# A change to a kernel

A Trainium2 kernel in raw Bass. Each change is traced through the code before it is run; then its result is given, and at the end why.

## The inputs

From the reference program:

~~~python
D_MODEL = 1024
BATCH = 1
SEQ = 128
DEPTH = 1
DEC_BATCH = 1
DEC_SEQ = 1024
PAST_LEN = 128
GRID_W = 64
ML_HEADS = 4
ML_DK = 128
ML_DV = 128
ML_WIDTH = ML_HEADS * ML_DV
HG_HEADS = 4
HG_DK = 128
HG_DV = 128
HG_WIDTH = HG_HEADS * HG_DV
AT_HEADS = 8
AT_KV_HEADS = 2
AT_GROUP = AT_HEADS // AT_KV_HEADS
AT_HD = 64
AT_WIDTH = AT_HEADS * AT_HD
N_BRANCH = 3
BRANCH_W = ML_WIDTH
FFN_HIDDEN = -(-8 * D_MODEL // (3 * 256)) * 256
CHUNK = 64
Q_BLOCK = 128
ROPE_THETA = 10000.0
EPS = 1e-6
IN_SIZES = (ML_HEADS * ML_DK, ML_HEADS * ML_DK, ML_WIDTH, ML_WIDTH, 2 * 2 * ML_HEADS,
            HG_HEADS * HG_DK, 2 * HG_HEADS * HG_DK, HG_WIDTH, HG_WIDTH,
            AT_HEADS * AT_HD, AT_KV_HEADS * AT_HD, AT_KV_HEADS * AT_HD, N_BRANCH * D_MODEL)
IN_COLS = 2 * ML_HEADS * ML_DK + 2 * ML_WIDTH + 4 * ML_HEADS + 3 * HG_HEADS * HG_DK + 2 * HG_WIDTH + (AT_HEADS + 2 * AT_KV_HEADS) * AT_HD + N_BRANCH * D_MODEL
~~~

The reference program's inputs, by name, type and shape:

~~~text
x_prompt: float32 [1, 128, 1024]
x_sample: float32 [1, 1024, 1024]
c: float32 [1, 1024]
cache_k: float32 [1, 1, 128, 2, 64]
cache_v: float32 [1, 1, 128, 2, 64]
state_ml_C: float32 [1, 1, 2, 4, 128, 128]
state_ml_n: float32 [1, 1, 2, 4, 128]
state_ml_m: float32 [1, 1, 2, 4]
state_hg_S: float32 [1, 1, 2, 4, 128, 128]
c_ctx: float32 [1024]
w_ada: float32 [1, 1024, 6144]
b_ada: float32 [1, 6144]
norm1_g: float32 [1, 1024]
norm2_g: float32 [1, 1024]
w_in: float32 [1, 1024, 8464]
ml_gate_b: float32 [1, 2, 2, 4]
ml_norm_g: float32 [1, 512]
hg_lb_logits: float32 [1, 2, 512]
hg_norm_g: float32 [1, 512]
q_norm_g: float32 [1, 64]
k_norm_g: float32 [1, 64]
w_branch: float32 [1, 3, 512, 1024]
w_out: float32 [1, 1024, 1024]
w_ffn_in: float32 [1, 1024, 5632]
w_ffn_out: float32 [1, 2816, 1024]
final_g: float32 [1024]
~~~

## The kernel

This version passes the check below. Parts that the changes do not touch are left out, as marked.

~~~python
from contextlib import ExitStack
import concourse.bass as bass
import numpy as np
from concourse import mybir
F32 = mybir.dt.float32
F32R = mybir.dt.float32r
I32 = mybir.dt.int32
BF16 = mybir.dt.bfloat16
ALU = mybir.AluOpType
ACT = mybir.ActivationFunctionType
AX = mybir.AxisListType
P = 128
D = 1024
KD = D // P
CTX, LAT = 128, 1024
T = CTX + LAT
NT = T // P
TH = T // 3
HEADS = 4
DK = 128
AH, KV, HD = 8, 2, 64
# ... lines 22 to 28 left out
UNIT = KD * HALF
# ... lines 30 to 37 left out
GR = 32 + 4
# ... lines 39 to 41 left out
def three_passes(pe, out, lhs, rhs, first, last):
    for n, (a, b) in enumerate(HL):
        mm = pe.matmul(out, lhs[a], rhs[b], start=first and n == 0, stop=last and n == 2)
    return mm
class Core:
    pass
class Phase:
# ... lines 49 to 56 left out
    def sb(self, name, shape, dt=F32):
        return self.stack.enter_context(self.nc.sbuf_tensor(f"{self.tag}_{name}", shape, dt))
    def sem(self, name):
        handle = self.nc.alloc_semaphore(f"{self.tag}_{name}")
        self.sems.append(handle)
        return handle
# ... lines 63 to 66 left out
        self.eng, self.sem, self.n = eng, sem, 0
# ... lines 68 to 80 left out
def ada_rows(pe, g, bank, w):
    for k in range(KD):
        r = slice(32 * (k % 4), 32 * (k % 4) + 32)
        mm = pe.matmul(g.ps[r, bank, :], g.sc[:, k, :], w[:, k, :], start=k < 4, stop=k >= KD - 4)
    return mm
def ada_turn(pe, g, cols, b, row):
# ... lines 87 to 100 stand in the diff
    WK = WL + 16
    NR = 2
    GROUPS = ((0, 1), (1, 4), (5, 4))
    fill, xt = g.fill, g.xt
    with Phase(nc, "prj") as ph:
        fst = [ph.sb(f"fst{i}", [P, T]) for i in range(2)]
        gi, gf, cum, m, keep = (g.scratch[0:GR, n * T:n * T + T] for n in range(5))
# ... lines 108 to 114 stand in the diff
        mg = ph.sb("mg", [P, NT, 2, GR])
        rows = ph.sb("rows", [80, P])
        sig = ph.sb("sig", [P, 16])
        ss, ms, rstd, half = (ph.sb(n, [P, NT]) for n in ("ss", "ms", "rstd", "half"))
        grow = g.grow
# ... lines 120 to 126 stand in the diff
        ada_in = [ph.sem(f"ada_in{i}") for i in range(4)]
# ... lines 128 to 134 stand in the diff
        t_out = [ph.sem(f"t_out{i}") for i in range(6)]
        f_out = [ph.sem(f"f_out{i}") for i in range(2)]
        dve, gin, cleared, kept, mg_done = (ph.sem(n) for n in ("dve", "gin", "cleared", "kept", "mg_done"))
        g_mm, g_taken, absd, lns, gout = (ph.sem(n) for n in ("g_mm", "g_taken", "absd", "lns", "gout"))
# ... lines 139 to 141 left out
        VCOL, COLS, ROWS = ps[:, 7, 0:80], ps[:, 6, 0:32], (4, 5)
        TB = NTB + 1
        NB = TB + NFQ
        UW, UA = {}, {}
        BLOCKS = {3: (0, 1, 2), 4: (3, 4, 5), 5: (6, 7)}
        kinds = []
        for b in range(NB):
            if b < TB:
                UW[b] = (len(kinds), len(kinds) + 1)
                kinds += ["w", "w"]
            else:
                UW[b] = (len(kinds),)
# ... lines 154 to 157 left out
        w_count = lambda u: kinds[:u + 1].count("w")
        a_count = lambda u: kinds[:u + 1].count("a")
        blk_width = lambda b: WK if b == 0 else 512
        def w_source(b, s):
            if b == 0:
                return io["w_tok_last"][:, s * 4 * WK:(s + 1) * 4 * WK]
# ... lines 164 to 166 left out
        def _(sp):
            def load(u, src, width):
                if u >= NR:
                    if kinds[u - NR] == "w":
                        sp.wait_ge(lo_done, w_count(u - NR))
# ... lines 172 to 174 left out
            def weights(b):
                for s, u in enumerate(UW[b]):
# ... lines 177 to 182 left out
                n = src.shape[0] // P
                sp.dma_start(rows[at:at + n, :], src.rearrange("(r c) -> r c", c=P)).then_inc(rows_in, 16)
                at += n
            xs_src = lambda lo, n: io["x_sample"][P * lo - P:P * (lo + n) - P, :].rearrange("(t p) d -> p t d", p=P)
# ... lines 187 to 198 stand in the diff
            for b in range(1, NB):
                if b == 3:
                    sp.wait_ge(turned, 24)
                    for q in range(4):
                        lo = (2048, 5120)[q // 2] + 512 * (q % 2)
                        for r in range(2):
                            sp.dma_start(brow[32 * q + r:32 * q + r + 1, :], io["b_ada"][lo:lo + 512].rearrange("(a n) -> a n", a=1)).then_inc(brow_in, 16)
                weights(b)
                for a in BLOCKS.get(b, ()):
                    for s, u in enumerate(UA[a]):
                        load(u, io["w_ada"][4 + a][:, 4 * s:4 * s + 4, :].rearrange("p k n -> p (k n)"), UNIT)
                if b == 5:
# ... lines 211 to 221 left out
                    with nc.allow_non_contiguous_dma(reason="a few small columns"):
# ... lines 223 to 232 left out
        def _(gp):
            gp.memset(g.ident[:], 0.0).then_inc(pool, 1)
            gp.memset(half[:], -0.5).then_inc(pool, 1)
            gp.wait_ge(pool, 1)
            gp.affine_select(out=g.ident[:], in_=g.ident[:], compare_op=ALU.not_equal, fill=1.0,
                             base=0, pattern=[[-1, P]], channel_multiplier=1).then_inc(ident_done, 1)
            gp.memset(g.sc[:], 0.0).then_inc(sc_clear, 1)
            gp.memset(mg[:], 0.0).then_inc(cleared, 1)
            for n, (t0, nt) in enumerate(GROUPS):
                gp.wait_ge(squared, t0 + nt)
# ... lines 243 to 249 stand in the diff
            gp.memset(keep[32:GR, P - 1:T:P], 0.0).then_inc(kept, 1)
        @block.tensor
        def _(pe):
            def turn(n):
                gi_, k = n // KD, n % KD
# ... lines 255 to 278 stand in the diff
                                      [x[b % 2][:, k * width:k * width + width] for x in w], k == 0, k == KD - 1)
                mm.then_inc(t_mm, 1)
                if i == NT - 1:
                    pe.sem_inc(blk_done, 1)
            def gate_turn(j):
                if j == 0:
                    pe.wait_ge(mg_done, 2 * NT)
                    pe.wait_ge(t_ev, NT)
                if j >= 2:
                    pe.wait_ge(g_taken, j - 1)
                for t in range(3):
                    mm = pe.transpose(ps[0:GR, 6 + j % 2, t * P:t * P + P], mg[:, 3 * (j // 2) + t, j % 2, :], g.ident[:])
                mm.then_inc(g_mm, 1)
            def product(a, s):
# ... lines 293 to 299 left out
                for k in range(4):
                    r = slice(32 * k, 32 * k + 32)
                    mm = pe.matmul(ps[r, 7, :], g.sc[:, 4 * s + k, :], raw[u % NR][:, 512 * k:512 * k + 512], start=s == 0, stop=s == 1)
                mm.then_inc(ada_used, 1)
            def gather(a):
                pe.wait_ge(arow_done, a + 1)
                if a < 4:
                    ada_turn(pe, g, COLS, a, arow).then_inc(turn_mm, 1)
                else:
                    pe.wait_ge(col_done, 1)
                    q = 32 * (a - 4)
                    pe.matmul(ps[q:q + 2, 6, :], g.sel[:], arow, start=True, stop=True).then_inc(sum_mm, 1)
            pe.wait_ge(ident_done, 1)
            pe.wait_ge(rows_in, 80)
# ... lines 314 to 340 stand in the diff
                    gate_turn(i - 1)
                    gate_turn(i)
            for i in range(NT):
                tile(2, i)
# ... lines 345 to 353 left out
            for b in range(TB, NB):
                f = b - TB
                pe.wait_ge(lo_done, w_count(UW[b][-1]))
                if f == 0:
                    pe.wait_ge(t_ev, NT * TB)
                for c in range(2):
                    if f:
                        pe.wait_ge(f_ev, 2 * f + c - 1)
                    for t in range(3):
                        for k in range(KD):
                            mm = three_passes(pe, ps[:, 3 * c + t, 0:TH], [x[b % 2][:, k * HALF + c * P:k * HALF + c * P + P] for x in w],
                                              [x[:, k, t * TH:t * TH + TH] for x in g.h], k == 0, k == KD - 1)
                    mm.then_inc(f_mm, 1)
                pe.sem_inc(blk_done, 1)
            pe.wait_ge(sum_done, 4)
            fill.multiply(pe, 1)
        @block.scalar
        def _(act):
            def square(i):
# ... lines 373 to 384 stand in the diff
                    act.wait_ge(blk_done, b - 1)
                for s, u in enumerate(UW[b]):
                    act.wait_ge(raw_in[u % NR], 16 * (u // NR + 1))
                    act.activation(w[0][b % 2][:, width * s:width * s + width], raw[u % NR][:, 0:width], ACT.Copy).then_inc(hi_done, 1)
            FN = (ACT.Copy, ACT.Copy, ACT.Sigmoid, ACT.Copy, ACT.Silu, ACT.Copy)
# ... lines 390 to 396 stand in the diff
                    act.wait_ge(t_out[slot], 16 * (n // 6))
                if b == 0:
                    act.wait_ge(cleared, 1)
                    for d in range(2):
                        act.activation(mg[:, i, :, 32 * d:32 * d + HEADS],
                                       ps[:, bank, WL + 8 * d:WL + 8 * d + 8].rearrange("p (y h) -> p y h", y=2), ACT.Copy
                                       ).then_inc(mg_done, 1)
                act.activation(tst[slot][:, 0:width], ps[:, bank, 0:width], FN[b]).then_inc(t_ev, 1)
                act.wait_ge(t_ev, n + 1)
                act.dma_start(g.tok_dram[i * P:(i + 1) * P, col:col + width], tst[slot][:, 0:width]).then_inc(t_out[slot], 16)
            act.wait_ge(vcol_done, 1)
            act.activation(sig[:], g.vcol[:, 64:80], ACT.Sigmoid).then_inc(sig_done, 1)
            for i in range(5):
# ... lines 410 to 429 stand in the diff
                    hi(b + 1)
                for i in range(NT):
                    put_tok(b, i)
                    if b in BLOCKS and i == 4:
                        hi(b + 1)
                    if b == 1 and i == 7:
                        act.wait_ge(absd, 1)
                        act.activation(cum, cum, ACT.Exp, scale=-1.0).then_inc(lns, 1)
                        act.wait_ge(lns, 1)
                        act.activation(cum, cum, ACT.Ln, bias=1.0).then_inc(lns, 1)
            for b in range(TB, NB):
                f = b - TB
                if b + 1 < NB:
                    hi(b + 1)
# ... lines 444 to 459 left out
        def _(v):
            link = Chain(v, dve)
            def lo(b):
                width = 4 * blk_width(b)
                for s, u in enumerate(UW[b]):
                    at = slice(width * s, width * s + width)
                    v.wait_ge(hi_done, w_count(u))
                    v.tensor_tensor(w[1][b % 2][:, at], raw[u % NR][:, 0:width], w[0][b % 2][:, at].bitcast(F32),
                                    ALU.subtract).then_inc(lo_done, 1)
            def scale(n):
                t0, nt = GROUPS[n]
# ... lines 471 to 483 stand in the diff
                    v.wait_ge(turn_mm, a)
                elif a:
                    v.wait_ge(sum_mm, a - 4)
                v.tensor_copy(arow, ps[:, 7, :]).then_inc(arow_done, 1)
# ... lines 488 to 492 left out
            def gates():
                for j in range(6):
                    ty, at = j % 2, slice(j // 2 * TH, j // 2 * TH + TH)
                    v.wait_ge(g_mm, j + 1)
                    v.tensor_scalar((gi, gf)[ty][:, at], ps[0:GR, 6 + ty, 0:TH], bias[:, ty:ty + 1], None, ALU.add).then_inc(g_taken, 1)
# ... lines 498 to 503 left out
                link(v.tensor_tensor(gf, m, cum, ALU.subtract))
                v.wait_ge(kept, 3)
                for d in range(2):
                    at = slice(32 * d, 32 * d + HEADS)
                    def run(x, lo, hi):
# ... lines 509 to 518 left out
                tiles = lambda x: x[:].rearrange("h (n p) -> h n p", p=P)
                wide = lambda x: x[:].unsqueeze(2).broadcast_to([GR, NT, P])
                v.tensor_tensor(u[:], cum, m, ALU.subtract).then_inc(row_u, 1)
                v.tensor_tensor(a[:], gi, cum, ALU.subtract).then_inc(row_a, 1)
# ... lines 523 to 525 left out
                v.tensor_tensor(tiles(ws), tiles(u), wide(mp), ALU.add).then_inc(row_ws, 1)
                v.wait_ge(row_a, 1)
                v.tensor_tensor(tiles(wk), tiles(a), wide(ue), ALU.add).then_inc(row_wk, 1)
# ... lines 529 to 533 left out
            v.tensor_reduce(g.sel[:], g.ident[:].rearrange("p (j c) -> p c j", c=32)[:, 0:2, :], AX.X, ALU.add).then_inc(sel_done, 1)
            v.wait_ge(vcol_mm, 1)
            v.tensor_copy(g.vcol[:], VCOL).then_inc(vcol_done, 1)
# ... lines 537 to 539 left out
            v.tensor_tensor(g.sc[:, :, 0:2].rearrange("p k v -> p v k"), g.vcol[:, 64:80].rearrange("p (v k) -> p v k", v=2),
                            sig[:].rearrange("p (v k) -> p v k", v=2), ALU.mult).then_inc(sc_done, 1)
            def mod_row(b):
                if b >= 2:
                    v.wait_ge(col_mm, b - 1)
                v.wait_ge(row_mm, b + 1)
                v.tensor_copy(tst[b % 2], ps[:, ROWS[b % 2], :]).then_inc(row_done, 1)
            scale(0)
            scale(1)
# ... lines 549 to 562 stand in the diff
            gates()
            lo(3)
            for b in range(3, NB):
                for a in BLOCKS.get(b, ()):
                    copy_rows(a)
                    if a == 3:
                        v.wait_ge(turn_mm, 4)
                        columns(v, link, g, COLS, 1, col_done)
                if b + 1 < NB:
                    lo(b + 1)
# ... lines 573 to 578 left out
class Fill:
    def __init__(self, nc, hs, g, rows):
        sb = lambda name, shape, dt=F32: hs.enter_context(nc.sbuf_tensor(f"fill_{name}", shape, dt))
        with nc.sbuf_tensor("fill_rows", [98, 512], F32) as g.grow:
            pass
        third = sb("st2", [P, 512])
        with nc.sbuf_tensor("fill_xt", [P, NT, D], F32) as g.xt:
            pass
        with nc.sbuf_tensor("fill_scratch", [P, 6 * KD * P + 2 * TH], F32) as g.scratch:
            pass
        self.raw = [sb(f"raw{i}", [P, KD, P]) for i in range(2)]
        self.w = [[sb(f"w{n}{i}", [P, KD, P], F32R) for i in range(2)] for n in ("hi", "lo")]
        self.stage = [sb(f"st{i}", [P, TH])[:] for i in range(2)] + [third[:, 0:TH]]
        self.sems = []
        def sem(name):
            self.sems.append(nc.alloc_semaphore(f"fill_{name}"))
            return self.sems[-1]
        self.raw_in = [sem(f"raw_in{i}") for i in range(2)]
        self.out = [sem(f"out{i}") for i in range(3)]
        self.hi, self.lo, self.mm, self.ev = (sem(n) for n in ("hi", "lo", "mm", "ev"))
        self.g, self.rows, self.count = g, rows, len(rows)
        self.tiles = self.count + 2
        self.at = {"PE": 0, "ACT": 0, "DVE": 0, "SP": 0}
        self.pending = None
    def _next(self, who, n, most):
        lo = self.at[who]
        self.at[who] = min(lo + n, most)
        return range(lo, self.at[who])
    def bank(self, u):
        return 6 + u % 2 if u < FILL_ALONE else 7
    def load(self, sp, n):
        for j in self._next("SP", n, self.tiles):
            if j >= 2:
                sp.wait_ge(self.lo, j - 1)
            src = self.g.io["w_fill"][j].rearrange("p (k n) -> p k n", k=KD)
            sp.dma_start(self.raw[j % 2][:], src).then_inc(self.raw_in[j % 2], 16)
    def high(self, act, j):
# ... lines 616 to 619 left out
        act.activation(self.w[0][s][:], self.raw[s][:], ACT.Copy).then_inc(self.hi, 1)
    def low(self, v, j):
        s = j % 2
        v.wait_ge(self.hi, j + 1)
        v.tensor_tensor(self.w[1][s][:], self.raw[s][:], self.w[0][s][:].bitcast(F32), ALU.subtract).then_inc(self.lo, 1)
    def half(self, pe, b):
# ... lines 626 to 629 left out
        if b == 0:
            if t == 0:
                pe.wait_ge(self.lo, j + 1)
# ... lines 633 to 650 left out
    def store(self, act, n):
        for u in self._next("ACT", n, 3 * self.count):
# ... lines 653 to 656 left out
            act.activation(self.stage[t], self.g.ps[:, self.bank(u), 0:TH], ACT.Copy).then_inc(self.ev, 1)
# ... lines 658 to 662 left out
    def split(self, v, n):
        for u in self._next("DVE", n, 3 * self.count):
            if u >= 4 and u % 3 == 1 and u // 3 + 2 < self.tiles:
                self.low(v, u // 3 + 1)
# ... lines 667 to 670 left out
def mlstm(nc, g):
    io, ps = g.io, g.ps
    V1 = DK + 1
    SC, TR, CA, CB, YT, CT = range(6)
    OUT = (4, 0, 4)
    with Phase(nc, "mls") as ph:
# ... lines 677 to 687 left out
        cols = ph.sb("cols", [P, NT, 4])
# ... lines 689 to 696 left out
        sem = {n: ph.sem(n) for n in ("const", "r6", "wsl", "mol", "mask", "misc", "cols", "dx", "wsx", "qw", "smm", "pw",
# ... lines 698 to 703 left out
        def _(sp):
# ... lines 705 to 722 left out
            def late(h):
# ... lines 724 to 765 left out
        def _(pe):
# ... lines 767 to 804 left out
            def work(h):
# ... lines 806 to 827 left out
                pe.wait_ge(sem["cols"], 3 * h + 2)
# ... lines 829 to 847 left out
        def _(act):
            def columns_of(h):
# ... lines 850 to 852 left out
                act.activation(acol[:], c6[:, :, 0:2], ACT.Copy).then_inc(sem["cols"], 1)
                act.activation(cols[:], c6[:, :, 2:6], ACT.Exp).then_inc(sem["cols"], 1)
# ... lines 855 to 857 left out
                act.activation(decb[s][:], decb[s][:], ACT.Exp).then_inc(sem["cols"], 1)
                act.wait_ge(sem["cols"], 3 * h + 1)
# ... lines 860 to 869 left out
            def work(h):
# ... lines 871 to 886 left out
                act.activation(ms[:], ss[:], ACT.Copy, bias=EPS, scale=1.0 / DK).then_inc(sem["ms"], 1)
# ... lines 888 to 895 left out
                act.activation(yt[:].rearrange("p (a n) -> p a n", a=3), ps[:, CA:CA + 3, 0:TH], ACT.Copy,
                               scale=gn[s][:, 0:1]).then_inc(sem["yte"], 1)
# ... lines 898 to 908 left out
        def _(v):
            link = Chain(v, sem["dve"])
            QS = DK ** -0.5
            def work(h):
                s = h % 2
                for n in groups:
# ... lines 915 to 920 left out
                    if n == 0:
                        v.wait_ge(sem["cols"], 3 * h + 3)
# ... lines 923 to 988 left out
def hgrn(nc, g):
    io, ps = g.io, g.ps
    LEVELS = 8
    OUT = (4, 5, 6)
    with Phase(nc, "hgr") as ph:
        two = lambda name, shape: [ph.sb(f"{name}{s}", shape) for s in range(2)]
        g.first_y = [ph.sb(f"y{n}", [P, 4, TH], F32R) for n in ("hi", "lo")]
# ... lines 996 to 1010 left out
        sem = {n: ph.sem(n) for n in ("const", "mask", "hfl", "gates", "ini", "lmm", "pc", "upd", "far", "diag", "ktm", "kte",
                                      "smm", "dve", "ynext", "ynext_hi", "omm", "sq", "ss", "ms", "rstd", "yn", "ytm", "yte", "yout", "cout", "st")}
# ... lines 1013 to 1069 left out
        def _(pe):
            def level(h, l, dirs=(0, 1)):
                s = h % 2
                for d in dirs:
                    bank = 2 * (l % 2) + d
# ... lines 1075 to 1094 left out
            def work(h):
# ... lines 1096 to 1114 left out
                for d in range(2):
# ... lines 1116 to 1121 left out
                    for t in range(NT):
                        bank, col = 2 + 2 * d + t // 5, t % 5 * 64
# ... lines 1124 to 1128 left out
                def turn(m):
                    n, d = m // 2, m % 2
                    first = 3 * n if d == 0 else 6 - 3 * n
                    if m < 2:
                        pe.wait_ge(sem["upd"], 14 * h + 12 + d + 1)
                        pe.wait_ge(sem["far"], 4 * h + 2)
                    else:
                        pe.wait_ge(sem["kte"], 6 * h + m - 1)
                    for j in range(3):
                        c = slice((first + j) * P, (first + j) * P + P)
                        mm = pe.transpose(ps[:, m % 2, j * P:j * P + P], kp[:, d, c], g.ident[:])
                    mm.then_inc(sem["ktm"], 1)
# ... lines 1141 to 1186 left out
        def _(act):
            def retain(h):
# ... lines 1189 to 1191 left out
                act.activation(kp[:], hf[:], ACT.Sigmoid, scale=-1.0).then_inc(sem["gates"], 1)
# ... lines 1193 to 1250 left out
        def _(v):
# ... lines 1252 to 1260 left out
            def work(h):
# ... lines 1262 to 1266 left out
                def widen(l, d):
# ... lines 1268 to 1274 left out
                    wide = lambda b: t2[:, :, b:b + 1].broadcast_to([P, T // (2 * size), size])
# ... lines 1276 to 1281 left out
                    v.tensor_tensor(pair(kp)[:, :, kb, :], pair(kp)[:, :, kb, :], wide(qb), ALU.mult).then_inc(sem["upd"], 1)
# ... lines 1283 to 1291 left out
                for n in range(3):
                    for d in range(2):
# ... lines 1294 to 1314 left out
                        else:
                            v.sem_inc(sem["st"], 1)
# ... lines 1317 to 1345 left out
def attention(nc, g):
    io, ps = g.io, g.ps
# ... lines 1348 to 1351 left out
    QS = HD ** -0.5
    fill = g.fill
    with Phase(nc, "att") as ph:
        ph.sems += fill.sems
        kt = [ph.sb(f"kt{n}", [P, KV, NK * P], F32R) for n in ("hi", "lo")]
# ... lines 1357 to 1387 left out
        sem = {n: ph.sem(n) for n in names.split()}
# ... lines 1389 to 1394 left out
        def _(sp):
# ... lines 1396 to 1399 left out
            def branch_w():
                sp.wait_ge(fill.lo, fill.tiles)
# ... lines 1402 to 1432 left out
        def _(gp):
# ... lines 1434 to 1440 left out
            def rope(n):
# ... lines 1442 to 1447 left out
                for e in range(2):
# ... lines 1449 to 1452 left out
                    gp.tensor_tensor(o[:, :, :, e], u1[:], u2[:], ALU.subtract if e == 0 else ALU.add).then_inc(sem["rope"], 1)
# ... lines 1454 to 1466 left out
        def _(pe):
            def branch(units):
                for u in units:
                    t, c = branch_unit(u)
                    if u in (0, 2):
                        pe.wait_ge(fill.lo, fill.tiles - 1 + u // 2)
# ... lines 1473 to 1588 left out
            pe.sem_inc(sem["pv"], 3)
# ... lines 1590 to 1607 left out
        def _(act):
# ... lines 1609 to 1634 left out
            for n in range(12):
# ... lines 1636 to 1638 left out
                act.activation(kt[part][0:rows, kv, t0 * P:(t0 + nt) * P], ps[0:rows, n % 6, 0:nt * P], ACT.Copy).then_inc(sem["kte"], 1)
# ... lines 1640 to 1645 left out
            for c in range(AH):
                act.activation(prc[:, c * P:c * P + P], ps[:, 4 + c // G, c % G * P:c % G * P + P], ACT.Exp,
                               bias=mxc[:, c:c + 1], scale=QS).then_inc(sem["cex"], 1)
# ... lines 1649 to 1652 left out
            act.sem_inc(sem["ex"], 3)
            act.sem_inc(sem["yout"], 16)
# ... lines 1655 to 1666 left out
            def group(i, kv, more):
# ... lines 1668 to 1670 left out
                for j in range(NT):
                    act.wait_ge(sem["s2"], 9 * n + j + 1)
                    act.wait_ge(sem["pv"], 9 * n + j + 1)
                    act.activation(pt[j % 3][:], ps[:, ST + j % 3, :], ACT.Exp, scale=QS).then_inc(sem["ex"], 1)
# ... lines 1675 to 1706 left out
        def _(v):
            link = Chain(v, sem["dve"])
            wide = lambda x, n: x.unsqueeze(2).broadcast_to([P, n, HD])
            flat = lambda x: x.rearrange("p t h d -> p (t h) d")
            def weight_lo():
                v.wait_ge(sem["b0wh"], 1)
                v.tensor_tensor(g.wt[:, 3, :], g.wraw[:, 0:2048], g.wt[:, 1, :].bitcast(F32), ALU.subtract).then_inc(sem["b0wl"], 1)
            def branch_lo(c):
                v.wait_ge(sem["b0yh"], c)
                at = slice(c * TH, c * TH + TH)
                v.tensor_tensor(g.ys0[:, 4:8, at], g.ys0[:, 4:8, at].bitcast(F32), g.ys0[:, 0:4, at].bitcast(F32),
                                ALU.subtract).then_inc(sem["b0yl"], 1)
# ... lines 1719 to 1734 left out
            v.sem_inc(sem["kpow"], 2)
# ... lines 1736 to 1749 left out
            for kv in range(KV):
                v.tensor_tensor(kpart[1][:, :, kv, 1:H1], kr[:, :, kv, :], kpart[0][:, :, kv, 0:HD].bitcast(F32),
                                ALU.subtract).then_inc(sem["knd"], 1)
# ... lines 1753 to 1759 left out
            def norm_b(n, table):
# ... lines 1761 to 1763 left out
                v.tensor_tensor(qn[:], q[:], wide(qrs[:], AH), ALU.mult).then_inc(sem["qd"], 1)
            def split(kv, done):
                x = qr[:].rearrange("p (a k) d -> p k a d", k=KV)[:, kv]
                link(v.tensor_copy(qpart[kv][:, :, 1:H1], x))
                v.tensor_tensor(qpart[kv][:, :, H1:H2], x, qpart[kv][:, :, 1:H1].bitcast(F32), ALU.subtract).then_inc(done, 1)
# ... lines 1769 to 1774 left out
            split(0, sem["cpart"])
            split(1, sem["cpart"])
# ... lines 1777 to 1783 left out
            split(0, sem["part"])
            split(1, sem["part"])
# ... lines 1786 to 1795 left out
            v.sem_inc(sem["on"], 1)
            def shift(n, kv, a):
# ... lines 1798 to 1806 left out
            def ahead(kv):
                if kv == 0:
                    return
                for k in range(4):
                    v.wait_ge(sem["mlhi"], k + 1)
                    v.tensor_tensor(g.ys0[:, 4 + k, :], g.ys0[:, 4 + k, :].bitcast(F32), g.ys0[:, k, :].bitcast(F32),
                                    ALU.subtract).then_inc(sem["b1lo"], 1)
                for b in range(2):
                    v.wait_ge(sem["mlhi"], 5 + b)
                    v.tensor_tensor(g.wt[:, 2 + b, :], g.wraw[:, 2048 * b:2048 * b + 2048], g.wt[:, b, :].bitcast(F32),
                                    ALU.subtract).then_inc(sem["b1lo"], 1)
            def tile(i, more, more2):
                for kv in range(KV):
                    if more:
                        if kv == 0:
                            v.wait_ge(sem["rope"], 6 * i + 12)
                            v.wait_ge(sem["ptm"], use(i, 0))
                        else:
                            v.wait_ge(sem["ptm"], use(i, 3))
                        split(kv, sem["part"])
                    else:
                        ahead(kv)
                    if kv == 0 or more:
                        for a in range(G):
                            shift(2 * i + kv + 1, 1 - kv, a)
                            if kv and more2 and a == 1:
                                norm_a(i + 3)
                            if kv and more2 and a == 2:
                                norm_b(i + 3, qtab[:, bass.ds(i + 2, 1)].rearrange("p a c d -> p (a c) d"))
                    normed(2 * i + kv, kv)
# ... lines 1837 to 1844 left out
def branch_tile(pe, ps, t, ws, y, banks=None, thirds=range(3)):
# ... lines 1846 to 1852 left out
GATE, UP, OUT = (2, 3, 6), (0, 1, 7), 4
def blend(nc, g):
    io, ps = g.io, g.ps
    KB, NB = 4, 3
    with Phase(nc, "mrg") as ph:
        wide = g.zb[:, 0:8 * T].rearrange("p (k t) -> p k t", t=T)
# ... lines 1859 to 1867 left out
        done = [g.xf[:, 6 + i, :] for i in range(2)]
# ... lines 1869 to 1886 left out
        dve, g_in, o_mm, gated, x1_done, squared = (ph.sem(n) for n in ("dve", "g_in", "o_mm", "gated", "x1_done", "squared"))
        pool, rstd_done, xs_done, turned = (ph.sem(n) for n in ("pool", "rstd_done", "xs_done", "turned"))
        scaled, h_full, h_hi, h_lo = (ph.sem(n) for n in ("scaled", "h_full", "h_hi", "h_lo"))
# ... lines 1890 to 1950 left out
        def _(act):
# ... lines 1952 to 1999 left out
            def split(i):
                act.wait_ge(h_full, i + 1)
                act.activation(h[0][:, :, i * P:i * P + P], hm[i % 2][:], ACT.Copy).then_inc(h_hi, 1)
# ... lines 2003 to 2013 left out
        def _(v):
# ... lines 2015 to 2078 left out
            def residual(i):
                who = min(i, 1)
# ... lines 2081 to 2088 left out
            def modulated(i):
                who = min(i, 1)
# ... lines 2091 to 2098 left out
            def split(i):
                v.wait_ge(h_hi, i + 1)
                v.tensor_tensor(h[1][:, :, i * P:i * P + P], hm[i % 2], h[0][:, :, i * P:i * P + P].bitcast(F32),
                                ALU.subtract).then_inc(h_lo, 1)
# ... lines 2103 to 2115 left out
        def _(pe):
# ... lines 2117 to 2133 left out
            def turn(i):
                pe.wait_ge(xs_done, i + 1)
                if i >= 2:
                    pe.wait_ge(scaled, i - 1)
                for k in range(KD):
                    mm = pe.transpose(ps[:, 4 + 2 * (i % 2) + k // 4, k % 4 * P:k % 4 * P + P], xs[i % 2][:, k * P:k * P + P],
                                      g.ident[:])
                mm.then_inc(turned, 1)
# ... lines 2142 to 2174 left out
def ffn(nc, g):
    io, ps = g.io, g.ps
    with Phase(nc, "ffn") as ph:
# ... lines 2178 to 2196 left out
        prompt, squared, rstd_done, y_done, y_out = (ph.sem(n) for n in ("prompt", "squared", "rstd_done", "y_done", "y_out"))
        L, LS = NH - 1, 1
        LATE = (2, 0, 3, 1)
# ... lines 2200 to 2425 left out
        def _(pe):
# ... lines 2427 to 2463 left out
            def last_out(u):
# ... lines 2465 to 2470 left out
                if u < 9:
                    bank = OUT + u % 2
                    pe.wait_ge(added, 18 * (L - 1) + u + 1)
                else:
                    bank = LATE[(u - 9) % 4]
# ... lines 2476 to 2497 left out
def build(nc, io, outs):
    with ExitStack() as stack:
        g = Core()
        g.io, g.outs = io, outs
# ... lines 2502 to 2511 left out
        sb = lambda n, s, d=F32: stack.enter_context(nc.sbuf_tensor(n, s, d))
        g.ps = stack.enter_context(nc.psum_tensor("ps", [P, 8, 512], F32))
        g.ident = sb("ident", [P, P])
        g.mod = sb("mod", [P, 4, KD, 2])
        g.vcol = sb("vcol", [P, 80])
        g.sc = sb("sc", [P, KD, 32])
        g.sel = sb("sel", [P, 2])
        g.mcol = sb("mcol", [P, 16, 2])
        def operand(hs, name):
            return [hs.enter_context(nc.sbuf_tensor(f"{name}_{n}", [P, KD, T], F32R)) for n in ("hi", "lo")]
        with ExitStack() as hs:
            with nc.sbuf_tensor("hx", [P, 2 * KD * T], F32) as g.hx:
# ... lines 2524 to 2529 left out
        with nc.sbuf_tensor("yf", [P, NT, D], F32) as g.yf:
            pass
        g.ys0 = sb("ys0", [P, KD, T], F32R)
        with nc.sbuf_tensor("wtf", [P, 4, UNIT], F32) as g.wtf:
# ... lines 2534 to 2536 left out
        with nc.sbuf_tensor("wraw", [P, 2 * UNIT], F32) as g.wraw:
# ... lines 2538 to 2540 left out
        with nc.sbuf_tensor("merged", [P, KD, T], F32) as g.merged:
            pass
        g.mergedr = sb("mergedr", [P, KD * T], F32R)
        with nc.sbuf_tensor("xf", [P, KD, T], F32) as g.xf:
            pass
        g.xb = sb("xb", [P, KD, T], F32R)
        with nc.sbuf_tensor("zf", [P, 9 * T + D], F32) as g.zf:
# ... lines 2548 to 2559 left out
    at = {}
# ... lines 2561 to 2563 left out
        at[name] = w_in[:, pos:pos + n]
# ... lines 2565 to 2625 left out
    io = {name[3:]: nc.dram_tensor(name, a.shape, mybir.dt.from_np(a.dtype), kind="ExternalInput").ap()
          for name, a in arrays.items()}
# ... lines 2628 to 2636 left out
~~~

## The check

Each version is built for the chip and then run in the instruction-level simulator with its race detector on. The run must end, and the outputs must be finite and agree with the reference within bounds. A version can fail by a data race, a semaphore race, a deadlock, NaN or inf, wrong values, a read of memory that it has not written, or a refusal by the build. The simulator fills memory that was never written with NaN and refuses most reads of bytes that still belong to an earlier tile.

## Change 1, to the kernel above

~~~diff
--- before.py
+++ after.py
@@ -87,14 +87,15 @@
     for t in range(4):
         mm = pe.matmul(cols[:, 8 * b + 2 * t:8 * b + 2 * t + 2], row[:, t * P:t * P + P], g.sel[:], start=True, stop=True)
     return mm
-def columns(v, link, g, cols, n, done):
+def columns(v, link, g, cols, n, done, lo=0, hi=KD):
     b0 = 24 * n
-    bias = g.vcol[:, b0:b0 + 16].unsqueeze(2).broadcast_to([P, 16, 2])
-    link(v.tensor_tensor(g.mcol[:], cols.rearrange("p (t v) -> p t v", v=2), bias, ALU.add))
-    link(v.tensor_scalar(g.mcol[:, 8:16, :], g.mcol[:, 8:16, :], 1.0, None, ALU.add))
-    link(v.tensor_tensor(g.mod[:, 2 * n, :, :], g.mcol[:, 8:16, :],
-                         g.vcol[:, 48 + 8 * n:56 + 8 * n].unsqueeze(2).broadcast_to([P, 8, 2]), ALU.mult))
-    v.tensor_copy(g.mod[:, 2 * n + 1, :, :], g.mcol[:, 0:8, :]).then_inc(done, 1)
+    cols = cols.rearrange("p (t v) -> p t v", v=2)
+    shift, scale = slice(lo, hi), slice(KD + lo, KD + hi)
+    wide = lambda x: x.unsqueeze(2).broadcast_to([P, hi - lo, 2])
+    link(v.tensor_tensor(g.mcol[:, scale, :], cols[:, scale, :], wide(g.vcol[:, b0 + KD + lo:b0 + KD + hi]), ALU.add))
+    link(v.tensor_scalar(g.mcol[:, scale, :], g.mcol[:, scale, :], 1.0, None, ALU.add))
+    link(v.tensor_tensor(g.mod[:, 2 * n, lo:hi, :], g.mcol[:, scale, :], wide(g.vcol[:, 48 + 8 * n + lo:48 + 8 * n + hi]), ALU.mult))
+    v.tensor_tensor(g.mod[:, 2 * n + 1, lo:hi, :], cols[:, shift, :], wide(g.vcol[:, b0 + lo:b0 + hi]), ALU.add).then_inc(done, 1)
 def front(nc, g):
     io, ps = g.io, g.ps
     WL = 2 * P
@@ -108,7 +109,12 @@
         arow = g.scratch[:, 5 * T:5 * T + 512]
         brow = g.scratch[0:98, 5 * T + 512:5 * T + 1024]
         raw = [ph.sb(f"raw{i}", [P, UNIT]) for i in range(NR)]
-        w = [[ph.sb(f"w{n}{i}", [P, KD * 512], F32R) for i in range(2)] for n in ("hi", "lo")]
+        w, late = [[], []], []
+        for n in range(2):
+            w[n].append(ph.sb(f"w{('hi', 'lo')[n]}0", [P, KD * 512], F32R))
+            with nc.sbuf_tensor(f"prj_ada{n}", [P, KD * 512], F32) as block_ada:
+                late.append(block_ada)
+            w[n].append(ph.sb(f"w{('hi', 'lo')[n]}1", [P, KD * 512], F32R))
         stage = ph.sb("tst", [P, 6 * 512])
         tst = [stage[:, 512 * i:512 * i + 512] for i in range(6)]
         junk = stage[:, 1024:2048]
@@ -120,7 +126,14 @@
         bias, m0 = ph.sb("bias", [GR, 2]), ph.sb("m0", [GR, 1])
         mp, ue, dec = (ph.sb(n, [GR, NT]) for n in ("mp", "ue", "dec"))
         ctx_m = ph.sb("ctx_m", [GR, 1])
-        ada = [g.hx[:, 4096 * b:4096 * b + 4096].rearrange("p (k n) -> p k n", k=KD) for b in range(4)]
+        ADA = (0, 2, 1, 3)
+        ada = [x.rearrange("p (k n) -> p k n", k=KD) for x in (g.hx[:, 0:4096], g.hx[:, 4096:8192], late[0][:], late[1][:])]
+        turned_x = g.scratch[:, 0:KD * 5 * P].rearrange("p (k t) -> p k t", k=KD)
+        KH = KD // 2
+        SPLITS = ([(0, k) for k in range(KH)] + [(1, k) for k in range(KH)] + [(2, 0)]
+                  + [(0, k) for k in range(KH, KD)] + [(1, k) for k in range(KH, KD)] + [(2, k) for k in range(1, KD)])
+        nth = lambda n, k: SPLITS.index((n, k)) + 1
+        BANK0 = (0, 1, 2, 3, 7, 6, 0, 1, 2)
         full = g.hx[:, KD * T:2 * KD * T].rearrange("p (k t) -> p k t", k=KD)
         rows_in, pool, squared, rstd_done = ph.sem("rows_in"), ph.sem("pool"), ph.sem("squared"), ph.sem("rstd_done")
         x_in = [ph.sem(f"x_in{i}") for i in range(4)]
@@ -128,7 +141,7 @@
         ident_done, sc_clear, sel_done, sc_done = (ph.sem(n) for n in ("ident_done", "sc_clear", "sel_done", "sc_done"))
         vcol_mm, vcol_done, sig_done, mod_done = (ph.sem(n) for n in ("vcol_mm", "vcol_done", "sig_done", "mod_done"))
         row_mm, row_done, col_mm = ph.sem("row_mm"), ph.sem("row_done"), ph.sem("col_mm")
-        xs_done, turned, h_full, h_split = (ph.sem(n) for n in ("xs_done", "turned", "h_full", "h_split"))
+        xs_done, turned, turn_ev, h_full, h_split = (ph.sem(n) for n in ("xs_done", "turned", "turn_ev", "h_full", "h_split"))
         raw_in = [ph.sem(f"raw_in{i}") for i in range(NR)]
         hi_done, lo_done, blk_done = ph.sem("hi_done"), ph.sem("lo_done"), ph.sem("blk_done")
         t_mm, t_ev, f_mm, f_ev = ph.sem("t_mm"), ph.sem("t_ev"), ph.sem("f_mm"), ph.sem("f_ev")
@@ -187,12 +200,12 @@
             sp.dma_start(xt[:, 0, :], io["x_prompt"]).then_inc(x_in[0], 16)
             sp.dma_start(xt[:, 1:3, :], xs_src(1, 2)).then_inc(x_in[1], 16)
             sp.dma_start(xt[:, 3:5, :], xs_src(3, 2)).then_inc(x_in[2], 16)
-            sp.dma_start(ada[0], io["w_ada"][0]).then_inc(ada_in[0], 16)
-            sp.dma_start(ada[1], io["w_ada"][1]).then_inc(ada_in[1], 16)
+            sp.dma_start(ada[0], io["w_ada"][ADA[0]]).then_inc(ada_in[0], 16)
+            sp.dma_start(ada[1], io["w_ada"][ADA[1]]).then_inc(ada_in[1], 16)
             weights(0)
-            sp.dma_start(ada[2], io["w_ada"][2]).then_inc(ada_in[2], 16)
-            sp.dma_start(ada[3], io["w_ada"][3]).then_inc(ada_in[3], 16)
+            sp.dma_start(ada[2], io["w_ada"][ADA[2]]).then_inc(ada_in[2], 16)
             sp.dma_start(xt[:, 5:NT, :], xs_src(5, 4)).then_inc(x_in[3], 16)
+            sp.dma_start(ada[3], io["w_ada"][ADA[3]]).then_inc(ada_in[3], 16)
             sp.dma_start(bias[:], io["ml_gate_b"]).then_inc(gin, 16)
             with nc.allow_non_contiguous_dma(reason="one column"):
                 sp.dma_start(m0[:], io["ml_m0"]).then_inc(gin, 16)
@@ -243,7 +256,7 @@
                 gp.tensor_scalar(ms[:, t0:t0 + nt], ss[:, t0:t0 + nt], 1.0 / D, EPS, ALU.mult, ALU.add).then_inc(pool, 1)
                 gp.wait_ge(pool, 3 + n)
                 gp.tensor_tensor(rstd[:, t0:t0 + nt], ms[:, t0:t0 + nt], half[:, t0:t0 + nt], ALU.pow).then_inc(rstd_done, 1)
-            gp.wait_ge(turned, 24)
+            gp.wait_ge(h_full, 3 * KD)
             gp.memset(keep, 1.0).then_inc(kept, 1)
             gp.wait_ge(kept, 1)
             gp.memset(keep[0:HEADS, 0:T:P], 0.0).then_inc(kept, 1)
@@ -255,24 +268,40 @@
                 t0, nt = GROUPS[gi_]
                 if k == 0:
                     pe.wait_ge(xs_done, t0 + nt)
-                if n >= 4:
-                    pe.wait_ge(h_full, n - 3)
+                if gi_ == 2:
+                    bank = 4 + n % 2
+                    if k < 2:
+                        pe.wait_ge(row_done, 3 + k)
+                    else:
+                        pe.wait_ge(h_full, nth(2, k - 2))
+                else:
+                    bank = n % 4
+                    if n >= 4:
+                        pe.wait_ge(turn_ev, n - 3)
                 for i in range(nt):
-                    mm = pe.transpose(ps[:, n % 4, i * P:(i + 1) * P], xt[:, t0 + i, k * P:(k + 1) * P], g.ident[:])
+                    mm = pe.transpose(ps[:, bank, i * P:(i + 1) * P], xt[:, t0 + i, k * P:(k + 1) * P], g.ident[:])
                 mm.then_inc(turned, 1)
+            def gate_step(n, k, tiles):
+                pe.wait_ge(h_split, nth(n, k))
+                for i in tiles:
+                    mm = three_passes(pe, ps[:, BANK0[i], 0:WK], [x[:, k, i * P:i * P + P] for x in g.h],
+                                      [x[0][:, k * WK:k * WK + WK] for x in w], k == 0, k == KD - 1)
+                    if k == KD - 1:
+                        mm.then_inc(t_mm, 1)
+            def ada_product(n):
+                pe.wait_ge(ada_in[n], 16)
+                if n >= 2:
+                    pe.wait_ge(row_done, n - 1)
+                ada_rows(pe, g, ROWS[n % 2], ada[n]).then_inc(row_mm, 1)
+            def ada_columns(n):
+                pe.wait_ge(row_done, n + 1)
+                ada_turn(pe, g, COLS, ADA[n], tst[n % 2]).then_inc(col_mm, 1)
             def tile(b, i):
                 if i == 0:
                     pe.wait_ge(lo_done, w_count(UW[b][-1]))
-                if b == 0:
-                    pe.wait_ge(h_split, 8 if i == 0 else 16 if i < 5 else 24)
-                    bank = 4 + i % 4
-                    if i >= 4:
-                        pe.wait_ge(t_ev, i - 3)
-                else:
-                    n = NT * (b - 1) + i
-                    bank = n % 6
-                    if n >= 4:
-                        pe.wait_ge(t_ev, NT + max(n - 5, 0))
+                n = NT * (b - 1) + i
+                bank = n % 6
+                pe.wait_ge(t_ev, NT - 2 + min(n, 2) + max(n - 5, 0))
                 width = blk_width(b)
                 for k in range(KD):
                     mm = three_passes(pe, ps[:, bank, 0:width], [x[:, k, i * P:i * P + P] for x in g.h],
@@ -314,27 +343,44 @@
             pe.transpose(VCOL, rows[:], g.ident[0:80, 0:80]).then_inc(vcol_mm, 1)
             pe.wait_ge(sc_done, 1)
             pe.wait_ge(sel_done, 1)
-            for b in range(5):
-                if b < 4:
-                    pe.wait_ge(ada_in[b], 16)
-                    if b >= 2:
-                        pe.wait_ge(row_done, b - 1)
-                    ada_rows(pe, g, ROWS[b % 2], ada[b]).then_inc(row_mm, 1)
-                if b:
-                    pe.wait_ge(row_done, b)
-                    ada_turn(pe, g, COLS, b - 1, tst[(b - 1) % 2]).then_inc(col_mm, 1)
-            for n in range(16):
+            for n in range(8):
                 turn(n)
-            pe.wait_ge(mod_done, 1)
-            for i in (0, 1, 2, 3):
-                tile(0, i)
-            for n in range(16, 20):
+            ada_product(0)
+            for n in range(8, 12):
                 turn(n)
-            tile(0, 4)
-            for n in range(20, 24):
+            ada_product(1)
+            ada_columns(0)
+            for n in range(12, 16):
                 turn(n)
-            for i in range(5, NT):
-                tile(0, i)
+            ada_columns(1)
+            pe.wait_ge(turn_ev, 2 * KD)
+            pe.wait_ge(lo_done, w_count(UW[0][-1]))
+            for k in range(KH):
+                gate_step(0, k, (0,))
+            ada_product(2)
+            for k in range(KH):
+                gate_step(1, k, (1, 2, 3, 4))
+            ada_columns(2)
+            ada_product(3)
+            turn(16)
+            ada_columns(3)
+            turn(17)
+            for k in range(KH, KD):
+                gate_step(0, k, (0,))
+            for k in range(KH, KD):
+                gate_step(1, k, (1, 2, 3, 4))
+                turn(14 + k)
+            pe.wait_ge(mod_done, 2)
+            pe.wait_ge(t_ev, 1)
+            for k in range(KD):
+                gate_step(2, k, (5, 6))
+                if k < 2:
+                    turn(22 + k)
+            for i in (7, 8):
+                pe.wait_ge(t_ev, i - 5)
+                for k in range(KD):
+                    gate_step(2, k, (i,))
+            pe.sem_inc(blk_done, 1)
             for i in range(NT):
                 tile(1, i)
                 if i in (1, 3, 5):
@@ -373,12 +419,22 @@
                 if i:
                     act.wait_ge(squared, i)
                 act.activation(junk, xt[:, i, :], ACT.Square, accum_out=ss[:, i:i + 1]).then_inc(squared, 1)
-            def evict(n):
+            def keep_turn(n):
                 t0, nt = GROUPS[n // KD]
-                who = min(n // KD, 1)
                 act.wait_ge(turned, n + 1)
-                act.activation(full[:, n % KD, t0 * P:(t0 + nt) * P], ps[:, n % 4, 0:nt * P], ACT.Identity,
-                               bias=g.mod[:, 1, n % KD, who:who + 1], scale=g.mod[:, 0, n % KD, who:who + 1]).then_inc(h_full, 1)
+                act.activation(turned_x[:, n % KD, t0 * P:(t0 + nt) * P], ps[:, n % 4, 0:nt * P], ACT.Copy).then_inc(turn_ev, 1)
+            def modulate(n, k):
+                t0, nt = GROUPS[n]
+                at, who = slice(t0 * P, (t0 + nt) * P), min(n, 1)
+                if n < 2:
+                    if k == 0:
+                        act.wait_ge(turn_ev, KD * n + KD)
+                    x = turned_x[:, k, at]
+                else:
+                    act.wait_ge(turned, 2 * KD + k + 1)
+                    x = ps[:, 4 + k % 2, 0:nt * P]
+                act.activation(full[:, k, at], x, ACT.Identity,
+                               bias=g.mod[:, 1, k, who:who + 1], scale=g.mod[:, 0, k, who:who + 1]).then_inc(h_full, 1)
             def hi(b):
                 width = 4 * blk_width(b)
                 if b >= 2:
@@ -390,7 +446,7 @@
             def put_tok(b, i):
                 n = NT * b + i
                 slot = n % 6
-                bank = 4 + i % 4 if b == 0 else (n - NT) % 6
+                bank = BANK0[i] if b == 0 else (n - NT) % 6
                 width, col = (WL, 512 * NTB) if b == 0 else (512, 512 * b - 512)
                 act.wait_ge(t_mm, n + 1)
                 if n >= 6:
@@ -410,20 +466,32 @@
                 if i in (0, 1, 3):
                     act.wait_ge(x_in[(i + 1) // 2], 16)
                 square(i)
+            for n in range(12):
+                keep_turn(n)
             hi(0)
+            for n in range(12, 16):
+                keep_turn(n)
             act.wait_ge(mod_done, 1)
-            for n in range(16):
-                evict(n)
+            for n in range(2):
+                for k in range(KH):
+                    modulate(n, k)
             act.wait_ge(x_in[3], 16)
             for i in range(5, NT):
                 square(i)
+            act.wait_ge(squared, NT)
+            modulate(2, 0)
+            act.wait_ge(mod_done, 2)
+            for n in range(2):
+                for k in range(KH, KD):
+                    modulate(n, k)
+            modulate(2, 1)
             put_tok(0, 0)
+            for k in range(2, KD):
+                modulate(2, k)
             put_tok(0, 1)
-            for n in range(16, 24):
-                evict(n)
+            put_tok(0, 2)
             hi(1)
-            act.wait_ge(squared, NT)
-            for i in range(2, NT):
+            for i in range(3, NT):
                 put_tok(0, i)
             for b in range(1, TB):
                 if b not in BLOCKS:
@@ -471,13 +539,12 @@
                 v.wait_ge(rstd_done, n + 1)
                 for i in range(t0, t0 + nt):
                     v.tensor_scalar(xt[:, i, :], xt[:, i, :], rstd[:, i:i + 1], None, ALU.mult).then_inc(xs_done, 1)
-            def split(n):
+            def split(n, k):
                 t0, nt = GROUPS[n]
                 at = slice(t0 * P, (t0 + nt) * P)
-                for k in range(KD):
-                    v.wait_ge(h_full, KD * n + k + 1)
-                    link(v.tensor_copy(g.h[0][:, k, at], full[:, k, at]))
-                    v.tensor_tensor(g.h[1][:, k, at], full[:, k, at], g.h[0][:, k, at].bitcast(F32), ALU.subtract).then_inc(h_split, 1)
+                v.wait_ge(h_full, nth(n, k))
+                link(v.tensor_copy(g.h[0][:, k, at], full[:, k, at]))
+                v.tensor_tensor(g.h[1][:, k, at], full[:, k, at], g.h[0][:, k, at].bitcast(F32), ALU.subtract).then_inc(h_split, 1)
             def copy_rows(a):
                 v.wait_ge(ada_used, 2 * a + 2)
                 if 1 <= a <= 4:
@@ -549,14 +616,22 @@
             mod_row(0)
             mod_row(1)
             lo(0)
+            v.wait_ge(col_mm, 2)
+            columns(v, link, g, COLS, 0, mod_done, 0, KH)
+            for n in range(2):
+                for k in range(KH):
+                    split(n, k)
             mod_row(2)
+            scale(2)
             mod_row(3)
+            split(2, 0)
             v.wait_ge(col_mm, 4)
-            columns(v, link, g, COLS, 0, mod_done)
-            split(0)
-            split(1)
-            scale(2)
-            split(2)
+            columns(v, link, g, COLS, 0, mod_done, KH, KD)
+            for n in range(2):
+                for k in range(KH, KD):
+                    split(n, k)
+            for k in range(1, KD):
+                split(2, k)
             lo(1)
             lo(2)
             v.wait_ge(gin, 32)
~~~

### Trace

1. Hunks in order.
- `columns`: gains `lo`, `hi`; touches `g.mcol[:, 8+lo:8+hi]`, `g.mod`, `COLS` (bank 6), `mod_done`.
- `w`/`late`: `prj_ada0/1` opened and freed just before `whi1`/`wlo1`.
- `ada` moves to `hx[0:8192]` and `late`; new `turned_x` in `g.scratch[:, 0:5120]`, `SPLITS`, `nth`, `BANK0`.
- New semaphore `turn_ev`.
- SP loads reordered by `ADA`.
- GpSimd wait before `keep` becomes `h_full` 24.
- PE: `turn` banks and waits, `gate_step`, `ada_product`, `ada_columns`, `tile` wait, new order.
- ACT: `keep_turn`, `modulate`, `put_tok` bank, new order.
- DVE: `split(n, k)`, two `columns` calls, new order.

2. Counts on `h_full` and `h_split`. `SPLITS` gives (0,0..3)=1..4, (1,0..3)=5..8, (2,0)=9, (0,4..7)=10..13, (1,4..7)=14..17, (2,1..7)=18..24. ACT calls `modulate` and DVE calls `split` in exactly that order, so `nth` names the right increment.

3. `columns`. With `ADA = (0, 2, 1, 3)`, `ada_columns(0)` fills `COLS` 0:8 (pairs 0..3, shift) and `ada_columns(1)` fills 16:24 (pairs 8..11, scale). The call with `0, KH` behind `col_mm` 2 reads those pairs; `col_mm` 4 covers pairs 4..7 and 12..15.

4. `late` against `w[n][1]`. The buffers share bytes with the tensor allocated after each freed one. Is `hi(1)` ordered after `ada_product(2)`? ACT passes `mod_done` 2, which follows `col_mm` 4, `row_done` 4, `row_mm` 4. `lo(1)` comes after `mod_row(3)`, which waits `row_mm` 4. Both writes follow the last product. The first `split` into `g.h[0]` follows `col_mm` 2, hence products 0 and 1 on `hx[0:8192]`.

5. Where does `turned_x` lie? In `Fill.__init__`, `fill_xt` [P, 9, 1024] is opened and freed by `pass`, then `fill_scratch` [P, 6912] is opened and freed at once. The tensors after it, two `raw`, four `w`, two `st`, total 6·1024 + 2·384 = 6912, the size of the scratch, so a freed tensor's base is reused by the next allocation. `g.scratch` therefore starts where `g.xt` starts. The passing waits agree: `gp.wait_ge(turned, 24)` before `keep` and `sp.wait_ge(turned, 24)` before `brow` hold scratch writes until all transposes of `xt` are done. `turned_x` covers elements 0:5120, which are `xt` tiles 0 to 4, with `turned_x[:, k, t]` at 640·k + t.

6. `keep_turn` by hand, each waiting only `turned` n+1.
- n=0 writes 0:128, `xt[:, 0, 0:128]`, already read by `turn(0)`. Harmless.
- n=1 writes 640:768, `xt[:, 0, 640:768]`, the source of `turn(5)`.
- n=2 writes 1280:1408, `xt[:, 1, 256:384]`, a source of `turn(10)`.
- n=4 writes 2560:2688, tile 2; n=7 writes 4480:4608, tile 4.
- n=8 writes 128:640, tile 0, fully read by then; n=9 writes 768:1280, reaching `xt[:, 1, 0:256]`, read by turns 8 and 9.

Does `turn(5)` read before `keep_turn(1)` writes? It runs `pe.wait_ge(turn_ev, n - 3)` with n=5, so `turn_ev` ≥ 2, which is the completion of `keep_turn(1)`. The order is forced the wrong way round: on every schedule `xt[:, 0, 640:768]` is read after those bytes were written under `fill_scratch` with the transpose of column block 1. The pair is ordered by a semaphore, so it is no race; it is a read through `xt` of bytes holding another tensor's data. `turn(10)` waits `turn_ev` 7 and meets the same from n=2. If the run went on, `h` for the prompt and tiles 1 to 4 would be finite and wrong.

7. The same writes against `scale(1)`. DVE updates `xt[:, 1..4, :]` in place behind `rstd_done` 2. `keep_turn(2)` waits `turned` 3, which rests on `xs_done` 1, `sc_done` and `sel_done`, all raised before `scale(1)` on DVE. Nothing ties ACT's write of 1280:1408 to DVE's access of tile 1, in either direction. That is an unordered pair. It needs both `keep_turn(2)` and the tile 1 update, the latter behind `squared` 5 and two GpSimd instructions with a wait between them. `turn(5)` needs only `keep_turn(1)`, the second ACT instruction after `square(4)`. The two events are close in time.

8. PSUM banks 0 to 3. `turn_ev` n−3 frees bank n%4; `pe.wait_ge(turn_ev, 2 * KD)` frees all four before tiles 0..3 accumulate there. Tile 4 uses bank 7, where `VCOL` was copied out before `sc_done`. Tiles 6, 7, 8 reuse banks 0, 1, 2 behind `t_ev` 1, 2, 3. Tile 5 takes bank 6 behind `mod_done` 2, the last read of `COLS`.

9. Bank 6 between the halves. `ada_columns(2)` writes while the first `columns` might read? PE has passed `gate_step` waits on `h_split`, which follow `mod_done` 1 through `h_full`. That closes it. `ada_columns(3)` waits `row_done` 4, ahead of the second `columns`.

10. Banks 4 and 5. `turn(16)` waits `row_done` 3 (bank 4 copied), `turn(17)` waits 4 (bank 5). Later turns wait `h_full` at `nth(2, k-2)`: `turn(18)` needs 9, `turn(19)` needs 18. Is 18 reachable? `modulate(2, 1)` needs `turned` 18 and `mod_done` 2, neither behind `turn(19)`. `put_tok(0, 0)` needs `t_mm` 1 from `gate_step(0, 7)`, issued before `turn(18)`; `turn(20)` needs `modulate(2, 2)` behind `turned` 19. `turn(22)` and `turn(23)` need `turned` 21 and 22 on ACT's side. No cycle forms.

11. `tile` wait: n=0 gives `t_ev` 7, n=1 gives 8, n=2..5 give 9, n=6 gives 10, n=8 gives 12. Bank 0 was last drained by tile 6 (count 7), bank 1 by tile 7 (8), bank 2 by tile 8 (9). Counts match. `t_mm` rises in tile order 0, 1..4, 5, 6, 7, 8.

12. `tst` and `junk`. `ada_product(2)` waits `row_done` 1, looser than the 2 already passed at `ada_columns(1)`. `mod_row(2)` waits `col_mm` 1 before overwriting `tst[0]`. `put_tok(0, 0)` follows `mod_done` 2. `junk` is `tst[2]`, `tst[3]`, released by `act.wait_ge(squared, NT)`. `keep` (4608:5760) waits `h_full` 24, after all `turned_x` reads and `turned` 24; `gates` follows `split(2, 7)`.

13. Weighing. The build should accept the change: no net space is added and the operands are legal. The fault is the overlay of `turned_x` on live `xt` tiles 0 to 4. First in rank is `turn(5)` reading `xt[:, 0, 640:768]` after `keep_turn(1)` claimed those bytes, forced by `turn_ev` 2 and reached one ACT instruction earlier than the other fault. Close behind is the unordered `keep_turn(2)` against `scale(1)`, which could be reported as a race if DVE gets there first. Wrong values would follow only if neither is caught. The forecast is a refused read of bytes holding another tensor's data.

Verdict before the run: it reads memory that it has not written, or goes out of bounds (chance of passing: 3 in 100).

### Result

The version failed with a data race.

~~~text
RaceCondition: Single-core race (core 0)
READ(fill_xt) without proper synchronization with prior op WRITE(fill_scratch) which is Activation instruction #9, but this READ is only synchronized with Activation instructions through #6.
Prior Instruction I-3138 : ACT Activation wait:S[prj_turned]>=3 out=[dt.float32@fill_scratch_set+1280:[[6912, 128], [1, 128]]] in=[dt.float32@ps_set+1024:[[4096, 128], [1, 128]], 0, 1, 0] func=ActivationFunctionType.Copy  update:S[prj_turn_ev]++1
Current Instruction I-3661 : DVE TensorScalarPtr wait:S[prj_rstd_done]>=2 out=[dt.float32@fill_xt_set+1024:[[9216, 128], [1, 1024]]] in=[dt.float32@fill_xt_set+1024:[[9216, 128], [1, 1024]], dt.float32@prj_rstd_set+1:[[9, 128], [1, 1]]] op0=AluOpType.mult reverse0=False op1=AluOpType.bypass reverse1=False apply_transpose=False is_tensor_scalar_addr=False is_scalar_tensor_tensor=False is_tensor_tensor_scan=False negate_second_output=False  update:S[prj_xs_done]++1
~~~

## Trying a fix

Step 7 found it: the prior op, writing `fill_scratch` at +1280 behind `prj_turned` 3, is `keep_turn(2)`; the current READ of `fill_xt` at +1024 behind `prj_rstd_done` 2 is `scale(1)` on tile 1. Copies need bytes outside `xt`; `full` offers them, also curing step 6.

~~~diff
--- before.py
+++ after.py
@@ -129,5 +129,4 @@
         ADA = (0, 2, 1, 3)
         ada = [x.rearrange("p (k n) -> p k n", k=KD) for x in (g.hx[:, 0:4096], g.hx[:, 4096:8192], late[0][:], late[1][:])]
-        turned_x = g.scratch[:, 0:KD * 5 * P].rearrange("p (k t) -> p k t", k=KD)
         KH = KD // 2
         SPLITS = ([(0, k) for k in range(KH)] + [(1, k) for k in range(KH)] + [(2, 0)]
@@ -423,5 +422,5 @@
                 t0, nt = GROUPS[n // KD]
                 act.wait_ge(turned, n + 1)
-                act.activation(turned_x[:, n % KD, t0 * P:(t0 + nt) * P], ps[:, n % 4, 0:nt * P], ACT.Copy).then_inc(turn_ev, 1)
+                act.activation(full[:, n % KD, t0 * P:(t0 + nt) * P], ps[:, n % 4, 0:nt * P], ACT.Copy).then_inc(turn_ev, 1)
             def modulate(n, k):
                 t0, nt = GROUPS[n]
@@ -430,5 +429,5 @@
                     if k == 0:
                         act.wait_ge(turn_ev, KD * n + KD)
-                    x = turned_x[:, k, at]
+                    x = full[:, k, at]
                 else:
                     act.wait_ge(turned, 2 * KD + k + 1)
~~~

With `ada` in `hx[0:8192]` and `late`, `full` (`hx` from 9216) is free from the start. `modulate` scales the same elements in place behind `turn_ev` 8 and 16, and `split` still waits for `h_full`. No count or space total changes. Scratch writes still wait for all transposes. The risk is an unprinted use of the `hx` tail or `mcol`, or a later fault that this race hid; the recounted waits make a pass likely. Chance of passing: 87 in 100.

The patched version passed the check.

The run confirms that the reported race is gone and that the check finds no other fault in the patched version, which was not run on a chip. The patch cures the fault and keeps the change's order of work. That `full` is free from the start rests partly on left-out lines, which the pass bears out. The remaining `gp.wait_ge(h_full, 3 * KD)` is stricter than `keep` now needs: no copy is left in `g.scratch`, so `turned` 24 would do, as before the change.

## Why change 1 failed

The deciding rule is the message's: a read that overlaps another engine's earlier write must be synchronized with it. Before the change, `evict` wrote its results to `full`, and the scratch writes of `keep` and `brow` waited for `turned` 24.

A chip would be harmed. The Trainium skill, "Trainium Architecture — The Big Picture", calls unsynchronized access by two engines to the same memory a real hazard, and the code forces `turn(5)` and `turn(10)` to read overwritten bytes on every schedule.

The trace in hindsight. Steps 5 and 7 hold and decide the case, and so does step 6's map of the writes onto `xt`. Step 13 ranked the faults wrongly, putting `turn(5)` first as "reached one ACT instruction earlier". That lead settles nothing about which fault comes first. Turns 0 to 3 have no `turn_ev` wait (`if n >= 4`), so `keep_turn(2)` can follow `keep_turn(1)` directly, while `turn(5)` must wait for `keep_turn(1)` to complete.

Steps 6 and 13 also assumed that a semaphore-ordered read through `xt` is refused after a write under `fill_scratch`. The stated rule refuses most reads of bytes that belong to another tile, not all of them. No run shows that refusal.

Step 13's condition "if DVE gets there first" is false if it means ahead of ACT's write: ACT wrote first, and the race was reported at DVE's read. With no wait between the two, the pair is unordered whichever runs first.

To carry over. When a change places a new buffer on bytes that a live tensor also uses, map each new write onto the live tensor's elements and look for an order, direct or through other engines, against every engine still using them. A pair with no order in either direction is a race on every schedule and ranks above a refusal that the stated rule leaves open. A pair that is ordered still gives wrong values if the new write comes before a read that needs the old data.
